# Attention and gate-projection pipeline reordered into uniform steps on TensorE, ScalarE and VectorE; SBUF base aligned to whole 2 KiB rows

A Trainium2 kernel in raw Bass, reviewed for correctness before it was run.

## The reference

~~~python
import jax, jax.numpy as jnp
from jax import lax
import numpy as np
D_MODEL = 1024
BATCH = 1
SEQ = 512
DEPTH = 1
HEAD_DIM = 64
A_HEADS = 8
A_WIDTH = A_HEADS * HEAD_DIM
DECAY_LORA = 64
ICLR_LORA = 64
GATE_LORA = 160
GN_EPS = 64e-5
B_HEADS = 8
B_WIDTH = B_HEADS * HEAD_DIM
MOBA_BLOCK = 256
MOBA_TOP_K = 3
MOBA_Q_CHUNK = 16
FFN_HIDDEN = ((8 * D_MODEL // 3 + 255) // 256) * 256
RMS_EPS = 1e-6
SHIFT_WIDTH = 3 * A_WIDTH + DECAY_LORA + ICLR_LORA + GATE_LORA
PROJ_WIDTH = SHIFT_WIDTH + 3 * B_WIDTH + 2 * D_MODEL
kernel_name = "hybrid_rwkv7_moba_gated_block"
def _split(t, sizes):
    return jnp.split(t, [int(s) for s in np.cumsum(sizes)[:-1]], axis=-1)
def rms_norm(x, g):
    xf = x.astype(jnp.float32)
    y = xf * lax.rsqrt(jnp.mean(xf * xf, axis=-1, keepdims=True) + RMS_EPS)
    return (y * g.astype(jnp.float32)).astype(x.dtype)
def token_shift_mix(p, mu):
    prev = jnp.pad(p, ((0, 0), (1, 0), (0, 0)))[:, :-1]
    return p + mu * (prev - p)
def alibi_slopes(n_heads):
    return jnp.exp2(-8.0 * jnp.arange(1, n_heads + 1, dtype=jnp.float32) / n_heads)
def rwkv7_time_mix(r, k, v, wd, ad, gd, w0, w_decay_up, a0, w_iclr_up, w_gate_up,
                   k_k, k_a, r_k, ln_w, ln_b):
    B_, S_, _ = r.shape
    w_log = -jax.nn.softplus(-(w0 + jnp.tanh(wd) @ w_decay_up)) - 0.5
    decay = jnp.exp(-jnp.exp(w_log.astype(jnp.float32))).astype(r.dtype)
    a = jax.nn.sigmoid(a0 + ad @ w_iclr_up)
    g = jax.nn.sigmoid(gd) @ w_gate_up
    def heads(t):
        return t.reshape(B_, S_, A_HEADS, HEAD_DIM)
    kkf = heads(k * k_k).astype(jnp.float32)
    kk = (kkf / jnp.maximum(jnp.linalg.norm(kkf, axis=-1, keepdims=True), 1e-12)).astype(k.dtype)
    k = k * (1.0 + (a - 1.0) * k_a)
    rh, wh, kh, vh, ah = heads(r), heads(decay), heads(k), heads(v), heads(a)
    def step(state, inp):
        r_t, w_t, k_t, v_t, kk_t, a_t = inp
        sa = jnp.einsum('bhij,bhj->bhi', state, -kk_t)
        state = (state * w_t[:, :, None, :]
                 + sa[..., None] * (kk_t * a_t)[:, :, None, :]
                 + v_t[..., None] * k_t[:, :, None, :])
        y_t = jnp.einsum('bhij,bhj->bhi', state, r_t)
        return state, y_t
    xs = tuple(jnp.moveaxis(t, 1, 0) for t in (rh, wh, kh, vh, kk, ah))
    s0 = jnp.zeros((B_, A_HEADS, HEAD_DIM, HEAD_DIM), r.dtype)
    _, y = lax.scan(step, s0, xs)
    y = jnp.moveaxis(y, 0, 1)
    yf = y.astype(jnp.float32)
    mean = jnp.mean(yf, axis=-1, keepdims=True)
    var = jnp.mean(jnp.square(yf - mean), axis=-1, keepdims=True)
    y = ((yf - mean) * lax.rsqrt(var + GN_EPS)).astype(r.dtype).reshape(B_, S_, A_WIDTH)
    y = y * ln_w + ln_b
    bonus = jnp.sum(rh * kh * r_k, axis=-1, keepdims=True) * vh
    return (y + bonus.reshape(B_, S_, A_WIDTH)) * g
def moba_attention(q, k, v):
    B_, S_, _ = q.shape
    scale = HEAD_DIM ** -0.5
    def heads(t):
        return t.reshape(B_, S_, B_HEADS, HEAD_DIM).transpose(0, 2, 1, 3)
    q, k, v = heads(q), heads(k), heads(v)
    nb = -(-S_ // MOBA_BLOCK)
    pad = ((0, 0), (0, 0), (0, nb * MOBA_BLOCK - S_), (0, 0))
    kb = jnp.pad(k, pad).reshape(B_, B_HEADS, nb, MOBA_BLOCK, HEAD_DIM)
    vb = jnp.pad(v, pad).reshape(B_, B_HEADS, nb, MOBA_BLOCK, HEAD_DIM)
    k_mean = jnp.mean(kb.astype(jnp.float32), axis=3)
    gate = jnp.einsum('bhsd,bhnd->bhsn', q.astype(jnp.float32), k_mean)
    q_block = jnp.arange(S_) // MOBA_BLOCK
    fully_past = jnp.arange(nb)[None, :] < q_block[:, None]
    gate = jnp.where(fully_past, gate, -jnp.inf)
    n_sel = min(MOBA_TOP_K, nb)
    _, idx = lax.top_k(gate, n_sel)
    slopes = alibi_slopes(B_HEADS)
    gather_blocks = jax.vmap(jax.vmap(lambda blocks, ids: blocks[ids]))
    def chunk_fn(args):
        q_c, idx_c, t0 = args
        t = t0 + jnp.arange(MOBA_Q_CHUNK, dtype=jnp.int32)
        blk = t0 // MOBA_BLOCK
        k_sel = gather_blocks(kb, idx_c)
        v_sel = gather_blocks(vb, idx_c)
        s_sel = jnp.einsum('bhcd,bhcjkd->bhcjk', q_c, k_sel).astype(jnp.float32) * scale
        pos_sel = idx_c[..., None] * MOBA_BLOCK + jnp.arange(MOBA_BLOCK, dtype=jnp.int32)
        dist_sel = (t[:, None, None] - pos_sel).astype(jnp.float32)
        valid = jnp.arange(n_sel) < jnp.minimum(blk, n_sel)
        s_sel = jnp.where(valid[:, None], s_sel - slopes.reshape(1, -1, 1, 1, 1) * dist_sel, -jnp.inf)
        k_own = lax.dynamic_index_in_dim(kb, blk, axis=2, keepdims=False)
        v_own = lax.dynamic_index_in_dim(vb, blk, axis=2, keepdims=False)
        s_own = jnp.einsum('bhcd,bhkd->bhck', q_c, k_own).astype(jnp.float32) * scale
        dist_own = t[:, None] - (blk * MOBA_BLOCK + jnp.arange(MOBA_BLOCK, dtype=jnp.int32))[None, :]
        s_own = jnp.where(dist_own >= 0,
                          s_own - slopes.reshape(1, -1, 1, 1) * dist_own.astype(jnp.float32),
                          -jnp.inf)
        n_past = n_sel * MOBA_BLOCK
        scores = jnp.concatenate([s_sel.reshape(*s_sel.shape[:3], n_past), s_own], axis=-1)
        p = jax.nn.softmax(scores, axis=-1).astype(v_sel.dtype)
        p_sel = p[..., :n_past].reshape(s_sel.shape)
        p_own = p[..., n_past:]
        return (jnp.einsum('bhcjk,bhcjkd->bhcd', p_sel, v_sel)
                + jnp.einsum('bhck,bhkd->bhcd', p_own, v_own))
    n_chunks = S_ // MOBA_Q_CHUNK
    def to_chunks(t):
        return jnp.moveaxis(t.reshape(B_, B_HEADS, n_chunks, MOBA_Q_CHUNK, *t.shape[3:]), 2, 0)
    t0s = jnp.arange(n_chunks, dtype=jnp.int32) * MOBA_Q_CHUNK
    out = lax.map(chunk_fn, (to_chunks(q), to_chunks(idx), t0s))
    out = jnp.moveaxis(out, 0, 2).reshape(B_, B_HEADS, S_, HEAD_DIM)
    return out.transpose(0, 2, 1, 3).reshape(B_, S_, B_WIDTH)
def setup_inputs(seed: int = 0) -> dict:
    key = jax.random.key(seed)
    ks = jax.random.split(key, 22)
    L = DEPTH
    f32 = jnp.float32
    def nrm(k, shape, scale):
        return jax.random.normal(k, shape, f32) * scale
    return {
        "x": nrm(ks[0], (BATCH, SEQ, D_MODEL), 1.0),
        "norm_mix_g": 1.0 + nrm(ks[1], (L, D_MODEL), 0.02),
        "w_in": nrm(ks[2], (L, D_MODEL, PROJ_WIDTH), D_MODEL ** -0.5),
        "mu_shift": jax.random.uniform(ks[3], (L, SHIFT_WIDTH), f32),
        "w0": jax.random.uniform(ks[4], (L, A_WIDTH), f32, -6.0, 0.0),
        "w_decay_up": nrm(ks[5], (L, DECAY_LORA, A_WIDTH), 0.5 * DECAY_LORA ** -0.5),
        "a0": nrm(ks[6], (L, A_WIDTH), 0.5),
        "w_iclr_up": nrm(ks[7], (L, ICLR_LORA, A_WIDTH), ICLR_LORA ** -0.5),
        "w_gate_up": nrm(ks[8], (L, GATE_LORA, A_WIDTH), GATE_LORA ** -0.5),
        "k_k": 0.85 + nrm(ks[9], (L, A_WIDTH), 0.05),
        "k_a": 1.0 + nrm(ks[10], (L, A_WIDTH), 0.05),
        "r_k": nrm(ks[11], (L, A_HEADS, HEAD_DIM), 0.1),
        "ln_x_w": 1.0 + nrm(ks[12], (L, A_WIDTH), 0.02),
        "ln_x_b": nrm(ks[13], (L, A_WIDTH), 0.02),
        "w_up_a": nrm(ks[14], (L, A_WIDTH, D_MODEL), A_WIDTH ** -0.5),
        "w_up_b": nrm(ks[15], (L, B_WIDTH, D_MODEL), B_WIDTH ** -0.5),
        "w_o": nrm(ks[16], (L, D_MODEL, D_MODEL), D_MODEL ** -0.5),
        "norm_ffn_g": 1.0 + nrm(ks[17], (L, D_MODEL), 0.02),
        "w_ffn_in": nrm(ks[18], (L, D_MODEL, 2 * FFN_HIDDEN), D_MODEL ** -0.5),
        "w_ffn_out": nrm(ks[19], (L, FFN_HIDDEN, D_MODEL), FFN_HIDDEN ** -0.5),
        "norm_final_g": 1.0 + nrm(ks[20], (D_MODEL,), 0.02),
    }
def reference(x, norm_mix_g, w_in, mu_shift, w0, w_decay_up, a0, w_iclr_up, w_gate_up,
              k_k, k_a, r_k, ln_x_w, ln_x_b, w_up_a, w_up_b, w_o, norm_ffn_g,
              w_ffn_in, w_ffn_out, norm_final_g):
    for l in range(DEPTH):
        h = rms_norm(x, norm_mix_g[l])
        proj = h @ w_in[l]
        shift_part, q_b, k_b, v_b, gate_a, gate_b = _split(
            proj, [SHIFT_WIDTH, B_WIDTH, B_WIDTH, B_WIDTH, D_MODEL, D_MODEL])
        shift_part = token_shift_mix(shift_part, mu_shift[l])
        r_a, k_a_in, v_a, wd, ad, gd = _split(
            shift_part, [A_WIDTH, A_WIDTH, A_WIDTH, DECAY_LORA, ICLR_LORA, GATE_LORA])
        y_a = rwkv7_time_mix(r_a, k_a_in, v_a, wd, ad, gd, w0[l], w_decay_up[l], a0[l],
                             w_iclr_up[l], w_gate_up[l], k_k[l], k_a[l], r_k[l],
                             ln_x_w[l], ln_x_b[l]) @ w_up_a[l]
        y_b = moba_attention(q_b, k_b, v_b) @ w_up_b[l]
        mixed = jax.nn.sigmoid(gate_a) * y_a + jax.nn.sigmoid(gate_b) * y_b
        x = x + mixed @ w_o[l]
        h = rms_norm(x, norm_ffn_g[l])
        g_ff, u_ff = _split(h @ w_ffn_in[l], [FFN_HIDDEN, FFN_HIDDEN])
        x = x + (jax.nn.silu(g_ff) * u_ff) @ w_ffn_out[l]
    return rms_norm(x, norm_final_g)
_drawn_inputs = setup_inputs
def setup_inputs(seed=0):
    import zlib
    import numpy as np
    out = dict(_drawn_inputs(seed))
    spreads = {}
    factors = {'norm_mix_g': 3.801,
     'w_decay_up': 7.212,
     'k_k': 27.079,
     'k_a': 3.041,
     'ln_x_w': 61.998,
     'ln_x_b': 59.278,
     'norm_ffn_g': 11.659,
     'norm_final_g': 8.763}
    for name, (base, spread) in spreads.items():
        noise = np.random.default_rng([zlib.crc32(name.encode()), seed]).standard_normal(out[name].shape)
        drawn = base * np.exp(spread * noise) if base else spread * noise
        out[name] = __import__('jax').numpy.asarray(drawn.astype(out[name].dtype))
    for name, factor in factors.items():
        out[name] = (out[name] * factor).astype(out[name].dtype)
    return out
~~~

## The kernel before

This version passed the check below.

Parts that the change does not touch are left out, as marked.

~~~python
from contextlib import ExitStack
import concourse.bass as bass
from concourse import mybir
F32 = mybir.dt.float32
F32R = mybir.dt.float32r
U32 = mybir.dt.uint32
ALU = mybir.AluOpType
ACT = mybir.ActivationFunctionType
AX = mybir.AxisListType
P = 128
D = 1024
T = 512
KD = D // P
TT = T // P
HD = 64
AW = 512
NP_ = AW // P
NH = AW // HD
GL = 160
GH = GL // 2
F = 2816
FT = F // P
RMS_EPS = 1e-6
GN_EPS = 64e-5
CDEC = 0.6065306597126334
BIG = 1e30
QB = 32
NQ = P // QB
C_R, C_K, C_V = 0, 512, 1024
C_WD, C_GD = 1536, 1664
C_Q = 1824
C_KB, C_VB = C_Q + 512, C_Q + 1024
C_GA = C_Q + 1536
C_GB = C_GA + D
U_LORA = 0
U_RKV = 3
U_VB = 15
U_QK = 19
U_GATE = 27
U_UP = 43
U_WO = 51
U_FI = 59
U_FO = 103
N_UNITS = U_FO + FT
N_SHIFT = 15
WO_ORDER = [2, 3, 0, 1]
LAST = 3
RKV_TILE = [4, 5, 6, 7, 0, 1, 2, 3, 8, 9, 10, 11]
VB_BANK = [7, 0, 5, 6]
FILL_BANK = [7, 3]
NRAW = 2
NSPL = 4
LEAD = 3
PC = {}
_at = 0
for _n, _k in (("mu", 12), ("mu_wa", 1), ("mu_g", 2), ("w0", 4), ("a0", 4), ("k_k", 4), ("k_a", 4),
               ("r_k", 4), ("ln_w", 4), ("ln_b", 4), ("g_mix", 8), ("g_ffn", 8)):
    PC[_n] = (_at, _k)
    _at += _k
NPAR = _at
def build(nc, x, norm_mix_g, w_in, mu_shift, w0, w_decay_up, a0, w_iclr_up, w_gate_up, k_k, k_a, r_k,
          ln_x_w, ln_x_b, w_up_a, w_up_b, w_o, norm_ffn_g, w_ffn_in, w_ffn_out, norm_final_g, out):
    xd = x[0].rearrange("(t p) d -> p t d", p=P)
    outd = out[0].rearrange("(t p) d -> p t d", p=P)
    w_in, w_up_a, w_up_b, w_o = w_in[0], w_up_a[0], w_up_b[0], w_o[0]
    w_ffn_in, w_ffn_out = w_ffn_in[0], w_ffn_out[0]
    with ExitStack() as ctx:
        at = [(nc.sbuf_base + 31) // 32 * 32]
        def sb(name, shape, dt=F32):
            t = nc.alloc_sbuf_tensor_at(name, shape, dt, offset=at[0])
            n = 4
            for s in shape[1:]:
                n *= s
            at[0] += (n + 31) // 32 * 32
            assert at[0] <= nc.sbuf_usable_end, (name, at[0])
            return t
        def sem(name):
            return ctx.enter_context(nc.semaphore(name))
        PS = ctx.enter_context(nc.psum_tensor("PS", [P, 8, 512], F32))
        ident = sb("ident", [P, P])
        blk1 = sb("blk1", [P, P])
        par = sb("par", [P, NPAR])
        qk_dram = nc.dram_tensor("qk_scratch", (2 * NP_, P, T), F32).ap()
        m_dram = nc.dram_tensor("m_scratch", (NQ, NP_ * 2 * TT, QB, QB), F32).ap()
        t_dram = nc.dram_tensor("t_scratch", (NQ, NP_ * 2 * TT, QB, QB), F32).ap()
        omka = sb("omka", [P, 4])
        omu = sb("omu", [P, 16])
        hT_hi = sb("hT_hi", [P, KD, T], F32R)
        hT_lo = sb("hT_lo", [P, KD, T], F32R)
        wraw = sb("wraw", [P, NRAW, 1024])
        w_hi = sb("w_hi", [P, NSPL, 1024], F32R)
        w_lo = sb("w_lo", [P, NSPL, 1024], F32R)
        ss = sb("ss", [P, 3, TT])
        rstd = sb("rstd", [P, 3, TT])
        warm = sb("warm", [P, 4])
        base = at[0]
        yaT_hi = sb("yaT_hi", [P, NP_, T], F32R)
        yaT_lo = sb("yaT_lo", [P, NP_, T], F32R)
        mixers = at[0]
        at[0] = base
        lmix = sb("lmix", [P, 3, 512])
        assert at[0] <= mixers
        at[0] = base
        stage = sb("stage", [P, 2, NP_, T])
        at[0] = mixers
        xt = sb("xt", [P, TT, D])
        xn = sb("xn", [P, TT, D])
        junk = sb("junk", [P, D])
        prow = sb("prow", [P, P])
        tmpi = sb("tmpi", [P, P])
        at[0] = mixers
        MT_rb = sb("MT_rb", [P, NH, 2, P])
        LK_rk = sb("LK_rk", [P, NH, 2, P])
        v_at = at[0]
        at[0] = mixers
        rkvT = sb("rkvT", [P, 12, T])
        assert mixers + 8 * T * 4 == v_at
        gate_at = at[0]
        wupg = sb("wupg", [GH, 2, AW])
        gdT = sb("gdT", [GH, 2, T])
        gates_end = at[0]
        at[0] = gate_at
        gT = sb("gT", [P, NP_, T])
        assert at[0] == gates_end
        m_si = sb("m_si", [P, 2, P])
        lora_at = at[0]
        wupda = sb("wupda", [P, AW])
        loraT = sb("loraT", [P, T])
        resets = sb("resets", [P, T])
        at[0] = lora_at
        V_tok = sb("V_tok", [P, AW])
        B_tok_at = at[0]
        B_tok = sb("B_tok", [P, AW])
        K_tok = sb("K_tok", [P, AW])
        kkE_at = at[0]
        kkE_R = sb("kkE_R", [P, NP_, TT, 2, P])
        Bt_at = at[0]
        Bt = sb("Bt", [P, NP_, T])
        Kt = sb("Kt", [P, NP_, T])
        rk = sb("rk", [P, NP_, T])
        x63 = sb("x63", [P, NP_, TT])
        gmid = sb("gmid", [P, NP_, TT])
        gg = sb("gg", [P, NP_, TT])
        ysum = sb("ysum", [P, NH])
        yvar = sb("yvar", [P, NH])
        scratch = at[0]
        at[0] = base
        sq = sb("sq", [P, NP_, T])
        kk = sb("kk", [P, NP_, T])
        at[0] = scratch
        sg = sb("sg", [P, NP_, T])
        X = sb("X", [P, NP_, T])
# ... lines 153 to 161 left out
        S_tmp = sb("S_tmp", [P, NP_, HD])
        assert at[0] <= inverse_at
        at[0] = inverse_at
        Mb = sb("Mb", [P, QB, QB])
# ... lines 166 to 168 left out
        PR = sb("PR", [P, 2, 4, P])
# ... lines 170 to 176 left out
        top = (nc.sbuf_usable_end - TT * AW * 4) // 32 * 32
        assert at[0] <= top, (at[0], top)
        at[0] = top
        V_b = sb("V_b", [P, TT, AW])
# ... lines 181 to 186 left out
        PT = sb("PT", [P, 2, TT, P])
        nmax = sb("nmax", [P, 2, 2])
        rsum = sb("rsum", [P, 2, 2])
        rrec = sb("rrec", [P, 2, 2])
        assert at[0] <= gate_at
        at[0] = B_tok_at
        alibi = sb("alibi", [P, 2, T])
        assert at[0] <= kkE_at
        at[0] = kkE_at
        sc = sb("sc", [P, 2, 2, T])
        Pr = sb("Pr", [P, 2, 2, T])
        assert at[0] == Bt_at
        qkT = sb("qkT", [P, 2 * NP_, T])
        at[0] = mixed
# ... lines 201 to 204 left out
        mix_end = at[0]
        at[0] = base
        act_hi = sb("act_hi", [P, FT, T], F32R)
        act_lo = sb("act_lo", [P, FT, T], F32R)
# ... lines 209 to 214 left out
        gates = sb("gates", [P, KD, 2, T])
        assert at[0] <= top
        at[0] = base
        xn2 = sb("xn2", [P, TT, D])
        junk2 = sb("junk2", [P, D])
        at[0] = base
        x3 = sb("x3", [P, TT, D])
        fin = sb("fin", [P, TT, D])
# ... lines 223 to 357 left out
        def unit_width(u):
            return KD * GH if isinstance(u, int) and u in (U_LORA + 1, U_LORA + 2) else 1024
        def shift_bank(u):
            return 4 + u % 2 if u else 0
# ... lines 362 to 374 left out
        def _(sp):
# ... lines 376 to 446 left out
            def load_gates(k, fourth):
                load_cols(U_GATE + 2 * k, fourth, w_in, C_GA + k * P)
                load_cols(U_GATE + 2 * k + 1, fourth + 1, w_in, C_GB + k * P)
            def load_pair(p):
                for i in range(2):
# ... lines 452 to 455 left out
            for n in range(3, 2 * NP_ - 1):
                if n == 5:
                    load_cols(U_GATE, U_GATE, w_in, C_GA)
                if n == 6:
                    load_cols(U_GATE + 1, U_GATE + 1, w_in, C_GB)
                store_qk(n)
            sp.wait_ge(score_mm, 8 * TT)
            for p in range(NP_ - 1):
                load_pair(p)
            load_cols(U_GATE + 2, U_GATE + 2, w_in, C_GA + P)
            store_qk(2 * NP_ - 1)
            load_pair(NP_ - 1)
            load_cols(U_GATE + 3, U_GATE + 3, w_in, C_GB + P)
            with sp.Fori(1, KD // 2) as i:
                for m in range(2):
                    load_gates(2 * i + m, U_GATE + 2 * m)
            with sp.Fori(0, KD // 4) as i:
                for m in range(4):
# ... lines 474 to 503 left out
        def _(pool):
            n = [0]
            def link(ins):
                n[0] += 1
                ins.then_inc(pool_order, 1)
                pool.wait_ge(pool_order, n[0])
            pool.memset(warm[:], 1.0).then_inc(warm_set, 1)
            pool.memset(prow[:], 0.0).then_inc(prow_zero, 1)
            pool.wait_ge(prow_zero, 1)
            for r in param_rows[0::2]:
                load_param(pool, r, par_loaded_pool)
            link(pool.memset(tmpi[:], 1.0))
            link(pool.affine_select(out=ident[:], in_=tmpi[:], compare_op=ALU.is_equal, fill=0.0, base=0,
                                    pattern=[[-1, P]], channel_multiplier=1))
            link(pool.memset(blk1[:], 0.0))
            pool.memset(blk1[0:HD, 0:HD], 1.0)
            link(pool.memset(blk1[HD:P, HD:P], 1.0))
            pool.memset(ss[:, 2, :], 0.0).then_inc(consts, 1)
            pool.wait_ge(xT_ready, KD)
            pool.wait_ge(par_ready, 1)
            link(pool.memset(m_si[:], 1.0))
            for i in range(2):
                link(pool.affine_select(out=m_si[:, i, :], in_=m_si[:, i, :], compare_op=ALU.is_ge, fill=0.0,
                                        base=i - 1, pattern=[[1, P]], channel_multiplier=-1))
            link(pool.memset(Tb[:], 0.0))
            pool.memset(Tb[:].rearrange("b i j -> b (i j)")[:, 0:QB * QB:QB + 1], 1.0).then_inc(T_eye, 1)
# ... lines 530 to 608 left out
            def distances():
                link(pool.iota(dist[:].bitcast(mybir.dt.int32), pattern=[[-1, T]], base=T - P, channel_multiplier=1))
                link(pool.tensor_copy(dtmp[:], dist[:].bitcast(mybir.dt.int32)))
                link(pool.affine_select(out=dist[:], in_=dtmp[:], compare_op=ALU.is_ge, fill=BIG, base=T - P,
                                        pattern=[[-1, T]], channel_multiplier=1))
            for c in range(TT):
# ... lines 615 to 636 left out
        def _(act):
            def split_hi(u, fourth):
                s = fourth % NRAW
                act.wait_ge(w_loaded[s], (u - fourth % NRAW) // NRAW * 32 + 32 if isinstance(u, int)
# ... lines 641 to 645 left out
            def squares(src, junk_, which, t, ready, tile=None):
                tile = t if tile is None else tile
                act.wait_ge(*ready)
                if which or t:
                    act.wait_ge(ss_ready, which * TT + t)
                act.activation(junk_[:], src[:, tile, :], ACT.Square, accum_out=ss[:, which, t:t + 1])\
                   .then_inc(ss_ready, 1)
            def std(k):
                act.wait_ge(ms_ready, k + 1)
                act.activation(rstd[:, k // TT, k % TT:k % TT + 1], ss[:, k // TT, k % TT:k % TT + 1], ACT.Sqrt)\
                   .then_inc(std_ready, 1)
            act.wait_ge(warm_set, 1)
            act.activation(warm[:, 1:2], warm[:, 0:1], ACT.Sqrt)
            for t in range(TT):
                squares(xt, junk, 0, t, (x_loaded[t], 16))
# ... lines 661 to 663 left out
            for u in range(2):
                split_hi(u, u)
            def h_hi(which, name):
                for k in range(KD):
                    act.wait_ge(xT_ready, which * KD + k + 1)
                    if which == 0 and k == 0:
                        act.wait_ge(par_ready, 1)
                    act.activation(hT_hi[:, k, :], PS[:, k, :], ACT.Copy, scale=pc(name, k, 1))\
                       .then_inc(hhi_ready, 1)
            h_hi(0, "g_mix")
            split_hi(2, 2)
            def keep_part(u):
                np_ = GH if 0 < u < U_RKV else P
# ... lines 677 to 726 left out
            def tokens(c):
                for i, (dst, bank) in enumerate(((V_tok, 2), (B_tok, 3), (K_tok, 0))[0:3 if c < TT - 1 else 1]):
                    act.wait_ge(tok_mm, 3 * c + i + 1)
                    if c and i == 0:
                        act.wait_ge(s_mm, c)
                        act.wait_ge(y_mm, c)
# ... lines 733 to 776 left out
            for u in range(N_SHIFT):
                split_hi(u + LEAD, u + LEAD)
                if u == 3:
                    lora_inputs()
# ... lines 781 to 802 left out
            for j in range(4):
                split_hi(U_VB + j + LEAD, U_VB + j + LEAD)
                if j == 1:
                    for p in range(NP_):
# ... lines 807 to 813 left out
                if n >= 2:
                    act.wait_ge(qk_stored[n % 2], 16 * (n // 2))
                act.activation(stage[:, n % 2, :, T - P:T], cols(FILL_BANK[n % 2], "p (a b) -> p a b", b=P), ACT.Copy,
                               scale=1.0 if n % 2 else -HD ** -0.5).then_inc(fill_ready, 1)
            for c in range(TT):
                split_hi(U_QK + 2 * c + LEAD, U_QK + 2 * c + LEAD)
                tokens(c)
                fill_out(2 * c)
                if c:
                    y_affine(c - 1)
                join_32(c, 0)
                join_32(c, 1)
                join_64(c, 0)
                join_64(c, 1)
                if c:
                    ya_hi(c - 1)
                minus_u(c)
                if c + 1 < TT:
                    split_hi(U_QK + 2 * c + 1 + LEAD, U_QK + 2 * c + 1 + LEAD)
                fill_out(2 * c + 1)
                if c + 1 < TT:
                    ystd(c)
            act.activation(warm[:, 1:2], warm[:, 0:1], ACT.Exp)
            split_hi(U_GATE + LEAD - 1, U_GATE + LEAD - 1)
            def probs(m):
                n = P * (m % TT + 1)
                for e in range(2):
                    act.wait_ge(sc_ready, 2 * m + e + 1)
                    if m >= 2:
                        act.wait_ge(pT_mm, 2 * (m - 2) + e + 1)
                        act.wait_ge(rrec_ready, m - 1)
                    act.activation(Pr[:, m % 2, e, 0:n], sc[:, m % 2, e, 0:n], ACT.Exp, bias=nmax[:, m % 2, e:e + 1],
                                   scale=-1.0, accum_out=rsum[:, m % 2, e:e + 1]).then_inc(exp_ready, 1)
            def probs_T(m):
                n = P * (m % TT + 1)
                for e in range(2):
                    act.wait_ge(pT_mm, 2 * m + e + 1)
                    if m and e == 0:
                        act.wait_ge(pv_mm, m)
                    act.activation(PT[:, e].rearrange("p a b -> p (a b)")[:, 0:n], PS[:, 6 + e, 0:n], ACT.Copy)\
                       .then_inc(PT_ready, 1)
            def ob_hi(p):
                act.wait_ge(pv_mm, TT * (p + 1))
                act.activation(obT_hi[:, p, :], PS[:, 1, :], ACT.Copy).then_inc(obhi_ready, 1)
            probs(0)
            ystd(TT - 1)
            for m in range(TT * NP_):
                if m + 1 < TT * NP_:
                    probs(m + 1)
                probs_T(m)
                if m == 0:
                    y_affine(TT - 1)
                split_hi(U_GATE + m + LEAD, U_GATE + m + LEAD)
                if m == 1:
                    ya_hi(TT - 1)
                if m % TT == TT - 1:
                    ob_hi(m // TT)
            act.wait_ge(gates_stored, 2 * KD)
            def mix_hi(k):
                act.wait_ge(msum_ready, k + 1)
                act.activation(mixT_hi[:, k, :], msum[:, k % 2, :], ACT.Copy).then_inc(mixhi_ready, 1)
            for k in range(KD):
                if k == 1:
                    act.wait_ge(oblo_ready, NP_)
                act.activation(gates[:, KD - 1 - k], gates[:, KD - 1 - k], ACT.Sigmoid).then_inc(sgate_ready, 1)
                split_hi(U_UP + k + LEAD, U_UP + k + LEAD)
                if k:
                    mix_hi(k - 1)
            mix_hi(KD - 1)
            for k in range(KD - 1):
                split_hi(U_WO + k + LEAD, U_WO + k + LEAD)
            act.activation(warm[:, 2:3], warm[:, 0:1], ACT.Sqrt)
            for n, t in enumerate(WO_ORDER):
                squares(x2, junk2, 1, n, (x2_ready, n + 1), t)
                std(TT + n)
            split_hi(U_FI + 2, U_FI + 2)
            h_hi(1, "g_ffn")
            with act.Fori(0, FT // 2) as i:
                for j in range(2):
                    u = U_FI + 4 * i + 2 * j
                    f = U_FI + 2 * j
                    split_hi(u + LEAD, f + LEAD)
                    act.wait_ge(w_used, u + 1)
                    act.activation(sgf[:, j, :], PS[:, 2 * j, :], ACT.Sigmoid).then_inc(sgf_ready, 1)
                    split_hi(u + 1 + LEAD, f + 1 + LEAD)
                    act.wait_ge(prod_ready, 2 * i + j + 3)
                    act.activation(act_hi[:, bass.ds(2 * i + j, 1), :], prod[:, j:j + 1, :], ACT.Copy)\
                       .then_inc(acthi_ready, 1)
            with act.Fori(0, (FT - LEAD) // 4) as i:
                for j in range(4):
                    split_hi(U_FO + LEAD + 4 * i + j, U_FO + LEAD + j)
            for u in range(U_FO + LEAD + (FT - LEAD) // 4 * 4, N_UNITS):
                split_hi(u, u)
            act.activation(warm[:, 3:4], warm[:, 0:1], ACT.Sqrt)
            for n, t in enumerate(WO_ORDER):
                squares(x3, junk3, 2, n, (x3_ready, n + 1), t)
                std(2 * TT + n)
        @block.vector
        def _(dve):
            n = [0]
            def link(ins):
                n[0] += 1
                ins.then_inc(dve_order, 1)
                dve.wait_ge(dve_order, n[0])
            def split_lo(u, fourth):
                s, q = fourth % NRAW, fourth % NSPL
                dve.wait_ge(w_hi_ready, u + 1)
# ... lines 921 to 923 left out
            def mean_square(which, t):
                k = which * TT + t
                dve.wait_ge(ss_ready, k + 1)
                s = ss[:, which, t:t + 1]
                dve.tensor_scalar(s, s, 1.0 / D, RMS_EPS, ALU.mult, ALU.add).then_inc(ms_ready, 1)
            def norm(src, dst, which, t, tile=None):
                tile = t if tile is None else tile
                k = which * TT + t
                dve.wait_ge(std_ready, k + 1)
                r = rstd[:, which, t:t + 1]
                dve.reciprocal(r, r).then_inc(rstd_ready, 1)
                dve.wait_ge(rstd_ready, k + 1)
# ... lines 936 to 953 left out
            dve.tensor_scalar(omu[:, 12:15], par[:, PC["mu_wa"][0]:PC["mu_wa"][0] + 3], -1.0, 1.0, ALU.mult, ALU.add)\
               .then_inc(omu_ready, 1)
            split_lo(0, 0)
            split_lo(1, 1)
            h_lo(0, "g_mix")
            split_lo(2, 2)
            def shift(u):
                np_ = P
# ... lines 962 to 1013 left out
            def scores(c):
                if c == 0:
                    dve.wait_ge(score_zeros, 1)
                for q in range(8):
                    dve.wait_ge(score_mm, 8 * c + q + 1)
                    if c and q == 0:
                        dve.wait_ge(y_mm, c)
                    h = 4 * (q % 2) + 2 * (q % 4 // 2)
# ... lines 1022 to 1077 left out
            for u in range(N_SHIFT):
                split_lo(u + LEAD, u + LEAD)
                if u in (4, 5):
                    decay_sums(2 * (u - 4))
# ... lines 1082 to 1105 left out
            for j in range(QB - 1):
                if j in (0, 9, 17, 24):
                    late = (0, 9, 17, 24).index(j)
                    split_lo(U_VB + late + LEAD, U_VB + late + LEAD)
                eliminate(j)
            for p in range(NP_):
                bonus(p)
            for c in range(TT):
                more = c + 1 < TT
                scores(c)
                if c == 0:
                    transposed()
                split_lo(U_QK + 2 * c + LEAD, U_QK + 2 * c + LEAD)
                minus_32(c, 0)
                minus_32(c, 1)
                minus_64(c, 0)
                minus_64(c, 1)
                if c:
                    ya_lo(c - 1)
                state_g(c)
                if more:
                    split_lo(U_QK + 2 * c + 1 + LEAD, U_QK + 2 * c + 1 + LEAD)
                    state(c)
                else:
                    split_lo(U_GATE + LEAD - 1, U_GATE + LEAD - 1)
                y_centre(c)
                if more:
                    y_var(c)
                    y_rstd(c)
            dve.memset(ss[:, 0, 0:1], 0.0).then_inc(gmul_ready, 2)
            def score_bias(m):
                w = P * (m % TT + 1)
                for e in range(2):
                    dve.wait_ge(s_done, 2 * m + e + 1)
                    dve.wait_ge(alibi_ready, 2 * (m // TT) + e + 1)
                    if m >= 2:
                        dve.wait_ge(exp_ready, 2 * (m - 2) + e + 1)
                    dve.tensor_tensor_reduce(sc[:, m % 2, e, 0:w], PS[:, 2 + 2 * (m % 2) + e, 0:w],
                                             alibi[:, e, T - w:T], 1.0, 3e38, ALU.add, ALU.min,
                                             nmax[:, m % 2, e:e + 1]).then_inc(sc_ready, 1)
            def weights(m):
                n = P * (m % TT + 1)
                dve.wait_ge(exp_ready, 2 * m + 2)
                dve.reciprocal(rrec[:, m % 2, :], rsum[:, m % 2, :]).then_inc(rrec_ready, 1)
                dve.wait_ge(rrec_ready, m + 1)
                for e in range(2):
                    dve.tensor_scalar(Pr[:, m % 2, e, 0:n], Pr[:, m % 2, e, 0:n], rrec[:, m % 2, e:e + 1], None, ALU.mult)\
                       .then_inc(Pr_ready, 1)
            def ob_lo(p):
                dve.wait_ge(obhi_ready, p + 1)
                dve.tensor_tensor(obT_lo[:, p, :], PS[:, 1, :], obT_hi[:, p, :].bitcast(F32), ALU.subtract)\
                   .then_inc(oblo_ready, 1)
            def gate_copy(m):
                dve.wait_ge(w_used, U_GATE + m + 1)
                dve.tensor_copy(gates[:, KD - 1 - m // 2, m % 2, :], PS[:, 0, :]).then_inc(gates_stored, 1)
            score_bias(0)
            y_var(TT - 1)
            weights(0)
            score_bias(1)
            y_rstd(TT - 1)
            gate_copy(0)
            weights(1)
            split_lo(U_GATE + LEAD, U_GATE + LEAD)
            for m in range(1, TT * NP_):
                if m + 1 < TT * NP_:
                    score_bias(m + 1)
                    weights(m + 1)
                gate_copy(m)
                split_lo(U_GATE + m + LEAD, U_GATE + m + LEAD)
                if m == 1:
                    ya_lo(TT - 1)
                if m % TT == TT - 1:
                    ob_lo(m // TT)
            def mix_lo(k):
                dve.wait_ge(mixhi_ready, k + 1)
                dve.tensor_tensor(mixT_lo[:, k, :], msum[:, k % 2, :], mixT_hi[:, k, :].bitcast(F32), ALU.subtract)\
                   .then_inc(mixlo_ready, 1)
            for k in range(KD):
                split_lo(U_UP + k + LEAD, U_UP + k + LEAD)
                dve.wait_ge(sgate_ready, k + 1)
                dve.wait_ge(w_used, U_UP + k + 1)
                dve.tensor_tensor(gmul[:, k % 2], gates[:, KD - 1 - k], PS[:, 2 * (k % 2):2 * (k % 2) + 2, :], ALU.mult)\
                   .then_inc(gmul_ready, 1)
                if k:
                    mix_lo(k - 1)
            mix_lo(KD - 1)
            for k in range(KD - 1):
                split_lo(U_WO + k + LEAD, U_WO + k + LEAD)
            dve.memset(ss[:, 0, 0:1], 0.0).then_inc(prod_ready, 2)
            dve.wait_ge(x_again, 16 * TT)
            for n, t in enumerate(WO_ORDER):
                if n < TT - 1:
                    dve.wait_ge(wo_mm, n + 1)
                else:
                    dve.wait_ge(w_used, U_WO + KD)
                dve.tensor_tensor(x2[:, t, :].rearrange("p (a b) -> p a b", a=2),
                                  x2[:, t, :].rearrange("p (a b) -> p a b", a=2), PS[:, 2 * t:2 * t + 2, :],
                                  ALU.add).then_inc(x2_ready, 1)
                if n:
                    mean_square(1, n - 1)
                    norm(x2, xn2, 1, n - 1, WO_ORDER[n - 1])
            mean_square(1, TT - 1)
            norm(x2, xn2, 1, TT - 1, WO_ORDER[TT - 1])
            split_lo(U_FI + 2, U_FI + 2)
            h_lo(1, "g_ffn")
            with dve.Fori(0, FT // 2) as i:
                for j in range(2):
                    u = U_FI + 4 * i + 2 * j
                    f = U_FI + 2 * j
                    k = 2 * i + j
                    split_lo(u + LEAD, f + LEAD)
                    dve.wait_ge(sgf_ready, k + 1)
                    dve.tensor_tensor(gact[:, j, :], sgf[:, j, :], PS[:, 2 * j, :], ALU.mult).then_inc(gact_ready, 1)
                    split_lo(u + 1 + LEAD, f + 1 + LEAD)
                    dve.wait_ge(gact_ready, k + 1)
                    dve.wait_ge(w_used, u + 2)
                    dve.tensor_tensor(prod[:, j, :], gact[:, j, :], PS[:, 2 * j + 1, :], ALU.mult)\
                       .then_inc(prod_ready, 1)
                    dve.wait_ge(acthi_ready, k + 1)
                    dve.tensor_tensor(act_lo[:, bass.ds(k, 1), :], prod[:, j:j + 1, :],
                                      act_hi[:, bass.ds(k, 1), :].bitcast(F32), ALU.subtract)\
                       .then_inc(actlo_ready, 1)
            with dve.Fori(0, (FT - LEAD) // 4) as i:
                for j in range(4):
                    split_lo(U_FO + LEAD + 4 * i + j, U_FO + LEAD + j)
            for u in range(U_FO + LEAD + (FT - LEAD) // 4 * 4, N_UNITS):
                split_lo(u, u)
            def finish(n, t):
                mean_square(2, n)
                norm(None, None, 2, n)
                if n == 0:
                    dve.wait_ge(gfin_loaded, 16)
                dve.scalar_tensor_tensor(out=fin[:, t, :], in0=x3[:, t, :], scalar=rstd[:, 2, n:n + 1],
                                         in1=gfin[:], op0=ALU.mult, op1=ALU.mult).then_inc(fin_ready, 1)
            for n, t in enumerate(WO_ORDER):
# ... lines 1241 to 1248 left out
        def _(pe):
# ... lines 1250 to 1264 left out
            def transposes(which, src, order):
                for n, t in enumerate(order):
                    pe.wait_ge(xn_ready, which * TT + n + 1)
                    if which == 0 and n == TT - 1:
                        pe.wait_ge(par_loaded_pool, 16 * len(param_rows[0::2]))
                        pe.wait_ge(par_loaded_sp, 16 * len(param_rows[1::2]))
# ... lines 1271 to 1397 left out
            def fill(c, i, k0, nk):
                u = U_QK + 2 * c + i
                q = u % NSPL
                for k in range(k0, k0 + nk):
                    if k == 0:
                        take(u)
                        if i == 0 and c == 0:
                            pe.wait_ge(vb_ready, 1)
                        if i and c < TT - 1:
                            pe.wait_ge(tok_ready, 3 * c + 2)
                        elif i:
# ... lines 1409 to 1453 left out
            def outputs(c):
                pe.wait_ge(U_ready, 2 * c + 2)
                pe.wait_ge(G_ready, 2 * c + 2)
                for odd, bank in ((0, 4), (1, 5)):
                    for i in range(4):
                        h, sh = 2 * i + odd, 4 * odd + i
                        o = PS[:, bank, i * HD:(i + 1) * HD]
                        pe.matmul(o, LK_rk[:, sh, 1, :], V_tok[:, h * HD:(h + 1) * HD], start=i == 0, stop=False)
                        ins = pe.matmul(o, MT_rb[:, sh, 1, :], U_sb[:, sh, :], start=False, stop=c == 0 and i == 3)
                if c:
                    for i in range(4):
# ... lines 1465 to 1525 left out
            for c in range(TT):
# ... lines 1527 to 1549 left out
                outputs(c)
            def attn_scores(m):
                p, t = m // TT, m % TT
                a = 2 * ((p + 1) % NP_)
# ... lines 1554 to 1559 left out
                    pe.wait_ge(fill_ready, 2 * TT)
                else:
                    pe.wait_ge(yc_ready, TT)
                    pe.wait_ge(G_ready, 2 * TT)
                for e in range(2):
                    r = slice(HD * e, HD * e + HD)
                    pe.matmul(PS[:, 2 + 2 * (m % 2) + e, 0:P * (t + 1)], qkT[r, a, t * P:(t + 1) * P],
                              qkT[r, a + 1, 0:P * (t + 1)], start=True, stop=True).then_inc(s_done, 1)
            def probs_T(m):
                for e in range(2):
                    pe.wait_ge(Pr_ready, 2 * m + e + 1)
                    if m:
                        pe.wait_ge(PT_ready, 2 * (m - 1) + e + 1)
                    else:
                        pe.wait_ge(U_ready, 2 * TT)
                    for j in range(m % TT + 1):
                        ins = pe.transpose(PS[:, 6 + e, j * P:(j + 1) * P], Pr[:, m % 2, e, j * P:(j + 1) * P], ident[:])
                    ins.then_inc(pT_mm, 1)
            def values(m):
                p, t = m // TT, m % TT
                pe.wait_ge(PT_ready, 2 * m + 2)
                if m == 0:
                    pe.wait_ge(yT_ready, TT)
                elif t == 0:
                    pe.wait_ge(oblo_ready, p)
                for j in range(t + 1):
                    for e in range(2):
                        ins = pe.matmul(PS[HD * e:HD * e + HD, 1, t * P:(t + 1) * P],
                                        V_b[:, j, (2 * p + e) * HD:(2 * p + e + 1) * HD], PT[:, e, j, :],
                                        start=j == 0, stop=j == t)
                ins.then_inc(pv_mm, 1)
            def gate(n, half):
                u = U_GATE + n
                q = u % NSPL
                if half == 0:
                    take(u)
                    if n:
                        pe.wait_ge(gates_stored, n)
                    else:
                        pe.wait_ge(vb_ready, TT)
                for kt in range(4 * half, 4 * half + 4):
                    w = slice(kt * P, (kt + 1) * P)
                    ins = three(PS[:, 0, :], w_hi[:, q, w], w_lo[:, q, w], hT_hi[:, kt, :], hT_lo[:, kt, :],
                                kt == 0, kt == KD - 1)
                if half:
                    ins.then_inc(w_used, 1)
            attn_scores(0)
            for m in range(TT * NP_):
                gate(m, 0)
                if m + 1 < TT * NP_:
                    attn_scores(m + 1)
                if m == 0:
                    gate(0, 1)
                    probs_T(0)
                    y_T(TT - 1)
                else:
                    if m == 1:
                        values(0)
                    probs_T(m)
                    gate(m, 1)
                    values(m)
            pe.wait_ge(yalo_ready, TT)
            pe.wait_ge(gates_stored, 2 * KD)
            with pe.Fori(0, KD // 4) as i:
                for m in range(4):
                    u = U_UP + 4 * i + m
                    b = 2 * (m % 2)
                    take(u)
                    pe.wait_ge(gmul_ready, 4 * i + m + 1)
                    project(u, U_UP + m, b, act_=(yaT_hi, yaT_lo), nk=4)
                    pe.wait_ge(oblo_ready, NP_)
                    project(u, U_UP + m, b + 1, act_=(obT_hi, obT_lo), k0=4, nk=4).then_inc(w_used, 1)
            def by_rows(u, fourth, k, start, stop):
                q = fourth % NSPL
                take(u)
                pe.wait_ge(mixlo_ready, k + 1)
                for n, t in enumerate(WO_ORDER):
                    if k == 0 and t == 0:
                        pe.wait_ge(gmul_ready, KD + 2)
                    ts = slice(t * P, (t + 1) * P)
                    for h in range(2):
                        w = slice(512 * h, 512 * h + 512)
                        ins = three(PS[:, 2 * t + h, :], mixT_hi[:, k, ts], mixT_lo[:, k, ts], w_hi[:, q, w],
                                    w_lo[:, q, w], start, stop)
                    if stop and n < TT - 1:
                        ins.then_inc(wo_mm, 1)
                ins.then_inc(w_used, 1)
            for k in range(KD):
                by_rows(U_WO + k, U_WO + k, k, k == 0, k == KD - 1)
            pe.wait_ge(x2_ready, TT)
            transposes(1, xn2, WO_ORDER)
            with pe.Fori(0, FT // 2) as i:
                for j in range(2):
                    k = 2 * i + j
                    for g in range(2):
                        u = U_FI + 4 * i + 2 * j + g
                        f = U_FI + 2 * j + g
                        take(u)
                        if g == 0:
                            pe.wait_ge(prod_ready, k + 1)
                        project(u, f, 2 * j + g, fresh=KD if j == g == 0 else None).then_inc(w_used, 1)
            def down(k, t, start, stop):
                q = (U_FO + k) % NSPL
                ts = slice(t * P, (t + 1) * P)
                for h in range(2):
                    w = slice(512 * h, 512 * h + 512)
                    ins = three(PS[:, 2 * t + h, :], act_hi[:, k, ts], act_lo[:, k, ts], w_hi[:, q, w], w_lo[:, q, w],
                                start, stop)
                return ins
            for k in range(FT - LAST):
                take(U_FO + k)
                pe.wait_ge(actlo_ready, 1 if k == 0 else FT)
                for t in WO_ORDER:
                    if k == 0 and t == 0:
                        pe.wait_ge(prod_ready, FT + 2)
                    ins = down(k, t, k == 0, False)
# ... lines 1676 to 1681 left out
_INS = ["x", "norm_mix_g", "w_in", "mu_shift", "w0", "w_decay_up", "a0", "w_iclr_up", "w_gate_up", "k_k", "k_a",
        "r_k", "ln_x_w", "ln_x_b", "w_up_a", "w_up_b", "w_o", "norm_ffn_g", "w_ffn_in", "w_ffn_out", "norm_final_g"]
def kernel(**inputs):
# ... lines 1685 to 1690 left out
    for name in _INS:
        a = _np.ascontiguousarray(inputs[name])
        arrays[f"in_{name}_dram"] = a
        args.append(nc.dram_tensor(f"in_{name}_dram", a.shape, _mybir.dt.from_np(a.dtype), kind="ExternalInput").ap())
    args.append(nc.dram_tensor("out_0_dram", (1, T, D), _mybir.dt.float32, kind="ExternalOutput").ap())
# ... lines 1696 to 1699 left out
~~~

## The change

The sixteen attention steps are regrouped so that each engine runs the same sequence in nearly every step. TensorE finishes a whole gate unit, issues the next scores, transposes the current probabilities and multiplies the previous step's values. ScalarE and VectorE follow in matching order, and the split of each finished head pair moves one step later. The small statistics tiles move ahead of the large buffers, so that `hT_hi` and `base` start on a 2 KiB row.

~~~diff
--- before.py
+++ after.py
@@ -47,8 +47,9 @@
 LAST = 3
 RKV_TILE = [4, 5, 6, 7, 0, 1, 2, 3, 8, 9, 10, 11]
 VB_BANK = [7, 0, 5, 6]
 FILL_BANK = [7, 3]
+ROW = 4 * T
 NRAW = 2
 NSPL = 4
 LEAD = 3
 PC = {}
@@ -84,17 +85,19 @@
         m_dram = nc.dram_tensor("m_scratch", (NQ, NP_ * 2 * TT, QB, QB), F32).ap()
         t_dram = nc.dram_tensor("t_scratch", (NQ, NP_ * 2 * TT, QB, QB), F32).ap()
         omka = sb("omka", [P, 4])
         omu = sb("omu", [P, 16])
+        ss = sb("ss", [P, 3, TT])
+        rstd = sb("rstd", [P, 3, TT])
+        warm = sb("warm", [P, 4])
+        at[0] = (at[0] + ROW - 1) // ROW * ROW
         hT_hi = sb("hT_hi", [P, KD, T], F32R)
         hT_lo = sb("hT_lo", [P, KD, T], F32R)
         wraw = sb("wraw", [P, NRAW, 1024])
         w_hi = sb("w_hi", [P, NSPL, 1024], F32R)
         w_lo = sb("w_lo", [P, NSPL, 1024], F32R)
-        ss = sb("ss", [P, 3, TT])
-        rstd = sb("rstd", [P, 3, TT])
-        warm = sb("warm", [P, 4])
         base = at[0]
+        assert base % ROW == 0
         yaT_hi = sb("yaT_hi", [P, NP_, T], F32R)
         yaT_lo = sb("yaT_lo", [P, NP_, T], F32R)
         mixers = at[0]
         at[0] = base
@@ -856,19 +859,20 @@
                 act.wait_ge(pv_mm, TT * (p + 1))
                 act.activation(obT_hi[:, p, :], PS[:, 1, :], ACT.Copy).then_inc(obhi_ready, 1)
             probs(0)
             ystd(TT - 1)
-            for m in range(TT * NP_):
-                if m + 1 < TT * NP_:
-                    probs(m + 1)
-                probs_T(m)
-                if m == 0:
+            for n in range(TT * NP_):
+                probs_T(n)
+                if n and n % TT == 0:
+                    ob_hi(n // TT - 1)
+                if n == 0:
                     y_affine(TT - 1)
-                split_hi(U_GATE + m + LEAD, U_GATE + m + LEAD)
-                if m == 1:
+                if n + 1 < TT * NP_:
+                    probs(n + 1)
+                split_hi(U_GATE + n + LEAD, U_GATE + n + LEAD)
+                if n == 1:
                     ya_hi(TT - 1)
-                if m % TT == TT - 1:
-                    ob_hi(m // TT)
+            ob_hi(NP_ - 1)
             act.wait_ge(gates_stored, 2 * KD)
             def mix_hi(k):
                 act.wait_ge(msum_ready, k + 1)
                 act.activation(mixT_hi[:, k, :], msum[:, k % 2, :], ACT.Copy).then_inc(mixhi_ready, 1)
@@ -1160,23 +1164,21 @@
                 dve.tensor_copy(gates[:, KD - 1 - m // 2, m % 2, :], PS[:, 0, :]).then_inc(gates_stored, 1)
             score_bias(0)
             y_var(TT - 1)
             weights(0)
-            score_bias(1)
             y_rstd(TT - 1)
-            gate_copy(0)
-            weights(1)
-            split_lo(U_GATE + LEAD, U_GATE + LEAD)
-            for m in range(1, TT * NP_):
-                if m + 1 < TT * NP_:
-                    score_bias(m + 1)
-                    weights(m + 1)
-                gate_copy(m)
-                split_lo(U_GATE + m + LEAD, U_GATE + m + LEAD)
-                if m == 1:
+            for n in range(TT * NP_):
+                gate_copy(n)
+                if n + 1 < TT * NP_:
+                    score_bias(n + 1)
+                if n and n % TT == 0:
+                    ob_lo(n // TT - 1)
+                if n + 1 < TT * NP_:
+                    weights(n + 1)
+                split_lo(U_GATE + n + LEAD, U_GATE + n + LEAD)
+                if n == 1:
                     ya_lo(TT - 1)
-                if m % TT == TT - 1:
-                    ob_lo(m // TT)
+            ob_lo(NP_ - 1)
             def mix_lo(k):
                 dve.wait_ge(mixhi_ready, k + 1)
                 dve.tensor_tensor(mixT_lo[:, k, :], msum[:, k % 2, :], mixT_hi[:, k, :].bitcast(F32), ALU.subtract)\
                    .then_inc(mixlo_ready, 1)
@@ -1602,23 +1604,24 @@
                     ins = three(PS[:, 0, :], w_hi[:, q, w], w_lo[:, q, w], hT_hi[:, kt, :], hT_lo[:, kt, :],
                                 kt == 0, kt == KD - 1)
                 if half:
                     ins.then_inc(w_used, 1)
+            N_STEP = TT * NP_
             attn_scores(0)
-            for m in range(TT * NP_):
-                gate(m, 0)
-                if m + 1 < TT * NP_:
-                    attn_scores(m + 1)
-                if m == 0:
-                    gate(0, 1)
-                    probs_T(0)
+            for n in range(N_STEP - 1):
+                gate(n, 0)
+                gate(n, 1)
+                attn_scores(n + 1)
+                probs_T(n)
+                if n:
+                    values(n - 1)
+                else:
                     y_T(TT - 1)
-                else:
-                    if m == 1:
-                        values(0)
-                    probs_T(m)
-                    gate(m, 1)
-                    values(m)
+            gate(N_STEP - 1, 0)
+            probs_T(N_STEP - 1)
+            values(N_STEP - 2)
+            gate(N_STEP - 1, 1)
+            values(N_STEP - 1)
             pe.wait_ge(yalo_ready, TT)
             pe.wait_ge(gates_stored, 2 * KD)
             with pe.Fori(0, KD // 4) as i:
                 for m in range(4):
~~~

## The check

The check is the build for the chip, then a run in the instruction-level simulator with its race detector on. The run must end, and the outputs must be finite and agree with the reference within bounds. The ways it can end:

A. it passes
B. a data race: two accesses to the same memory (SBUF, PSUM or DRAM) that nothing orders, a PSUM bank conflict among them
C. a semaphore race: a wait that different increments can meet, or an increment or clear that is not ordered with a wait and can change what the wait sees
D. deadlock or hang: instructions wait on each other for ever, whether the build finds the cycle, the simulator stops, or the run times out
E. NaN or inf turns up in an output or on the way
F. wrong values: finite, but they differ from the reference by more than the check allows
G. a read of memory that was never written or still holds another tile's data, or an access out of bounds
H. the build refuses the kernel: no space, an operand or instruction that the hardware rules do not allow, or a check of the builder such as low-precision accumulation
I. the chip stops the program with an error

## The review, before the run

**Progress of the new order.** TensorE step n runs `gate(n, 0)`, `gate(n, 1)`, `attn_scores(n + 1)`, `probs_T(n)`, `values(n - 1)`.
- `probs_T(n)` needs `Pr_ready` 2n+2, from `weights(n)` in VectorE step n-1. That needs `probs(n)` in ScalarE step n-1, which follows `probs_T(n-1)`.
- At the pair edge n=4, `values(3)` raises `pv_mm` to 4, ScalarE runs `ob_hi(0)`, and VectorE runs `ob_lo(0)` after `score_bias(5)`. `values(4)` in step 5 waits for `oblo_ready` 1.
- At the tail, `values(14)` raises `pv_mm` to 15 before ScalarE's `probs_T(15)` needs it, and `values(15)` then gets `PT_ready` 32.

No cycle found. Each counter keeps its order and total: `gates_stored` 16, `pv_mm` 16, `oblo_ready` 4.

**PSUM.** Bank 0 is guarded by `gates_stored, n`. Bank 1 is guarded by `oblo_ready, p` and, at the start, `yT_ready`. Banks 6 and 7 are guarded by `PT_ready`. Banks 2 to 5 alternate by parity, and `gate_copy(15)` still follows `score_bias(15)`, so the up-projections remain ordered behind the score reads.

**Small buffers.** `sc` and `nmax` wait on `exp_ready`, `Pr` on `pT_mm`, `rsum` on `rrec_ready`, and `PT` on `pv_mm`. All are unchanged.

**Weight ring.** The units split in step n are still U_GATE+n+3. Their slot was last used by gate n-1, so the ring makes progress.

**Layout.** From `hT_hi` to `base` is 73728 bytes, which is 36 rows, so the new assert holds. The alignment costs less than 2 KiB. Whether that fits under `top` depends on left-out lines, so a small build risk remains. Distances between buffers laid out from `base` do not change.

**Least trusted: `gates` against `qkT`.** `gate_copy(m)` waits only for `w_used, U_GATE + m + 1`. Formerly `gate(m, 1)` came after `attn_scores(m + 1)` on TensorE, so this wait also proved that the next scores had read `qkT`. Now `gate(n, 1)` precedes `attn_scores(n + 1)`, and that guarantee is gone.

It matters if the two buffers share memory. The declaration that places `gates` is not fully shown, but the surrounding code points to overlap:
- `gates` is filled from the top down (`KD - 1 - m // 2`).
- `qkT` is rotated by `a = 2 * ((p + 1) % NP_)`, which puts the last pair in rows 0 and 1.
- Placing 32 KiB after `act_lo` and the FFN tiles would overrun `top`, and `mix_end` is a natural start.

Offsets from `base`, taking `mixed` right after the two `obT` tiles:
- `mixed` = 32768. Two 16 KiB `mixT` tiles, `msum` (4 KiB) and `gmul` (8 KiB) give `mix_end` = 77824.
- `Bt_at` = 72704, so `qkT` spans 72704 to 89088 in eight 2 KiB rows.
- `gates` would then start 2.5 rows into `qkT`.

`gate_copy(10)` writes slot 2, half 0, which is 86016 to 88064, or rows 6.5 to 7.5. Rows 6 and 7 are q and k of pair 2, used by scores 8 to 11. `attn_scores(11)` reads q columns 384 to 511 of row 6 and all of row 7, so both are hit.

In the old order `attn_scores(11)` was finished by then. In the new one, `w_used` for gate 10 releases the VectorE copy just as TensorE starts `attn_scores(11)`. TensorE waits for `gates_stored` 11 only in `gate(11, 0)`, and `score_bias(11)` comes after the copy on VectorE. Nothing orders the SBUF write against the read. The race detector should report this at step 10; without it the scores could be wrong.

The writes at n=11 to 15 cover rows whose reads are finished. Only an offset of four rows or more would clear step 10.

**Numerics.** The arithmetic is unchanged.

Chances: A 16%, B 65%, C 2%, D 5%, E 1%, F 4%, G 1%, H 5%, I 1%.

Forecast: B

## The result

The version read memory that it had not written, or went out of bounds.

~~~text
RuntimeError: Attempt to read data for sbuf tensor qkT_124 (id: 81) accessed memory that's potentially conflicting with
  - gates_136 (line 71, 
~~~

## The repair

A later version passed the same check. Against the failing version:

~~~diff
--- before.py
+++ after.py
@@ -1161,18 +1161,20 @@
                    .then_inc(oblo_ready, 1)
             def gate_copy(m):
                 dve.wait_ge(w_used, U_GATE + m + 1)
                 dve.tensor_copy(gates[:, KD - 1 - m // 2, m % 2, :], PS[:, 0, :]).then_inc(gates_stored, 1)
             score_bias(0)
             y_var(TT - 1)
             weights(0)
             y_rstd(TT - 1)
             for n in range(TT * NP_):
+                if n == 10:
+                    dve.wait_ge(s_done, 2 * n + 4)
                 gate_copy(n)
                 if n + 1 < TT * NP_:
                     score_bias(n + 1)
                 if n and n % TT == 0:
                     ob_lo(n // TT - 1)
                 if n + 1 < TT * NP_:
                     weights(n + 1)
                 split_lo(U_GATE + n + LEAD, U_GATE + n + LEAD)
                 if n == 1:
~~~

## Why

**The fault.** `gates` and `qkT` share SBUF, and the new order lets VectorE write `gates` over rows of `qkT` that TensorE has still to read. The message names this pair directly: a read for `qkT_124` touched memory that potentially conflicts with `gates_136`.

**What ordered them before.** `gate_copy(m)` has one wait, `dve.wait_ge(w_used, U_GATE + m + 1)`. That increment hangs on the last matmul of `gate(m, 1)`. From m=2 to m=14 the old loop ran `gate(m, 0)`, `attn_scores(m + 1)`, `probs_T(m)`, `gate(m, 1)`. TensorE matmuls complete in program order, so the increment also meant that `attn_scores(m + 1)` had read `qkT`. The new loop runs `gate(n, 0)`, `gate(n, 1)`, `attn_scores(n + 1)`. The increment now comes before those reads, and the wait no longer covers them.

VectorE's own order gave a second guarantee. The old loop ran `score_bias(m + 1)`, which waits for `s_done` 2m+4, before `gate_copy(m)`. The new loop runs `gate_copy(n)` first, so that guarantee is lost as well; the fault needs both moves.

**Where it bites.** `qkT` starts at `Bt_at`, 72704 bytes past `base`, in eight 2 KiB rows. Suppose `gates` starts at `mix_end`, taken as 77824; that value is inferred because its lines are left out. `gate_copy(10)` then writes slot 2, half 0: bytes 86016 to 88064, or rows 6.5 to 7.5 of `qkT`.

`attn_scores(11)` has p=2 and t=3, so a=6. It reads columns 384 to 511 of row 6 (6.75 to 7.0 in row units) and all of row 7. Both operands overlap the copy.

**Order of events, inferred under that layout.**
1. The last matmul of `gate(10, 1)` raises `w_used`.
2. That releases VectorE's copy, while TensorE goes on to `attn_scores(11)`.
3. The copy puts gate data in those bytes.
4. A `qkT` read finds them belonging to `gates`, and the simulator refuses the read.

**The repair.** It adds two lines:

`if n == 10:`
`dve.wait_ge(s_done, 2 * n + 4)`

The value is 24. `s_done` rises by two per `attn_scores` call, so 24 means calls 0 to 11 are complete, both heads of number 11 included. The copy that hits rows 6 and 7 now starts after their last reader. This is a cure, because it orders a write behind a read.

It adds no cycle in the lines shown. On VectorE the new wait precedes `gate_copy(10)`. On TensorE `attn_scores(11)` precedes `gate(11, 0)`, which is where `gates_stored` 11 is awaited. VectorE would in any case wait for `s_done` 24 in `score_bias(11)` later in the same step, so the wait only moves earlier.

**Why only step 10.** Under the same layout, copies 0 to 9 land above `qkT`. Copy 11 follows `gate(11, 1)`, which comes after `attn_scores(11)` on TensorE. Copies 12 to 15 reach rows 2.5 to 6.5, while scores 12 to 15 read rows 0 and 1.

**Unrelated lines.** The repair leaves the ScalarE reorder and the row alignment in place. Distances between buffers laid out from `base` were the same in the passing version, so the overlap existed there too.

**Not settled.** The message is cut off. It does not give the trip, which of the two matmuls failed, or the exact addresses. The placement of `gates` is inferred, though a repair limited to n=10 agrees with it.

## On a chip

Yes, it could do harm: nothing in the printed code orders the copy and the score matmuls, so `attn_scores(11)` could multiply gate values in place of q and k and give wrong attention scores. This rests on the code and on the Trainium skill's "Trainium Architecture — The Big Picture", which calls unsynchronised concurrent access to the same memory a real hazard. No chip run is shown, and whether the copy lands before the read depends on timing.

## The review in hindsight

The review found the cause but chose another letter: it forecast B and gave G 1%. The deciding step was to ask what `w_used, U_GATE + m + 1` had proved before: "Now `gate(n, 1)` precedes `attn_scores(n + 1)`, and that guarantee is gone." Its offsets then led to `gate_copy(10)` against `attn_scores(11)`, the step the repair guards.

The letter went wrong at "The race detector should report this at step 10". That assumed the race detector would speak first. When two differently named tensors share bytes and the overwrite reaches them before the late read, the simulator's refusal to read another tile's bytes can stop the run instead, and it did.

One sentence was also too strong: "Only an offset of four rows or more would clear step 10." An offset of at most 1.75 rows would clear that step too, because the copy would then end at row 6.75, where the q read begins. Other steps would have needed checking. The estimate of 2.5 rows is unaffected.

## What to carry to other kernels

When instructions are reordered on one engine, list every wait elsewhere on a semaphore raised by the moved work, and ask what else that increment used to prove. Ask too which waits an instruction has been moved ahead of on its own engine. A wait written for a PSUM bank can also protect an SBUF buffer that shares memory with the destination. For buffers that overlap by offset, work out which rows each trip writes and which trip reads them last. Such an overwrite may be reported as a read of another tensor's memory and not as a race.
